# A change to a kernel

A Trainium2 kernel in Tile for eight cores. Each change is traced through the code before it is run; then its result is given, and at the end why.

## The inputs

From the reference program:

~~~python
D_MODEL = 1024
BATCH = 1
SEQ = 1024
DEPTH = 1
SB_HEADS = 8
SB_HEAD_DIM = 128
SB_WIDTH = SB_HEADS * SB_HEAD_DIM
SB_BLOCK = 128
GDN_HEADS = 8
GDN_HEAD_DIM = 128
GDN_WIDTH = GDN_HEADS * GDN_HEAD_DIM
GDN_CONV = 4
GDN_CHUNK = 64
PEER_HEADS = 8
PEER_N_KEYS = 128
PEER_N_EXPERTS = PEER_N_KEYS * PEER_N_KEYS
PEER_D_KEY = 256
PEER_HALF = PEER_D_KEY // 2
PEER_TOPK = 16
PEER_TOKEN_BLOCK = 128
IN_WIDTH = 3 * SB_WIDTH + 3 * GDN_WIDTH + GDN_WIDTH + 2 * GDN_HEADS + 2 * D_MODEL
EPS = 1e-6
kernel_name = "hybrid_stickbreak_gdn_peer_block"
_drawn_inputs = setup_float32
def setup_float32(seed: int = 0) -> dict:
    key = jax.random.key(0)
    ks = jax.random.split(key, 20)
    f32 = jnp.float32
    nrm = lambda k, shape, scale: jax.random.normal(k, shape, f32) * scale
    gain = lambda k, shape: 1.0 + 0.02 * jax.random.normal(k, shape, f32)
    dt = jnp.exp(jax.random.uniform(ks[7], (DEPTH, GDN_HEADS), f32, np.log(1e-3), np.log(1e-1)))
    return {
        "x": jax.random.normal(ks[0], (BATCH, SEQ, D_MODEL), f32),
        "mix_norm_w": gain(ks[1], (DEPTH, D_MODEL)),
        "w_in": nrm(ks[2], (DEPTH, D_MODEL, IN_WIDTH), D_MODEL ** -0.5),
        "sb_q_norm_w": gain(ks[3], (DEPTH, SB_HEAD_DIM)),
        "sb_k_norm_w": gain(ks[4], (DEPTH, SB_HEAD_DIM)),
        "gdn_conv_w": nrm(ks[5], (DEPTH, GDN_CONV, 3 * GDN_WIDTH), GDN_CONV ** -0.5),
        "gdn_a_log": jnp.log(jax.random.uniform(ks[6], (DEPTH, GDN_HEADS), f32, 1.0, 16.0)),
        "gdn_dt_bias": dt + jnp.log(-jnp.expm1(-dt)),
        "gdn_out_norm_w": gain(ks[8], (DEPTH, GDN_HEAD_DIM)),
        "w_branch_sb": nrm(ks[9], (DEPTH, SB_WIDTH, D_MODEL), SB_WIDTH ** -0.5),
        "w_branch_gdn": nrm(ks[10], (DEPTH, GDN_WIDTH, D_MODEL), GDN_WIDTH ** -0.5),
        "w_out": nrm(ks[11], (DEPTH, D_MODEL, D_MODEL), D_MODEL ** -0.5),
        "ffn_norm_w": gain(ks[12], (DEPTH, D_MODEL)),
        "peer_w_q": nrm(ks[13], (DEPTH, D_MODEL, PEER_HEADS * PEER_D_KEY), D_MODEL ** -0.5),
        "peer_keys1": nrm(ks[14], (DEPTH, PEER_HEADS, PEER_N_KEYS, PEER_HALF), PEER_HALF ** -0.5),
        "peer_keys2": nrm(ks[15], (DEPTH, PEER_HEADS, PEER_N_KEYS, PEER_HALF), PEER_HALF ** -0.5),
        "peer_u": nrm(ks[16], (DEPTH, PEER_N_EXPERTS, D_MODEL), D_MODEL ** -0.5),
        "peer_v": nrm(ks[17], (DEPTH, PEER_N_EXPERTS, D_MODEL), PEER_TOPK ** -0.5),
    }
def setup_float32(seed=0):
    import zlib
    import numpy as np
    out = dict(_drawn_inputs(seed))
    spreads = {}
    factors = {'mix_norm_w': 2.896,
     'sb_q_norm_w': 7.777,
     'sb_k_norm_w': 7.49,
     'gdn_out_norm_w': 4.96,
     'ffn_norm_w': 24.874}
    for name, (base, spread) in spreads.items():
        noise = np.random.default_rng([zlib.crc32(name.encode()), seed]).standard_normal(out[name].shape)
        drawn = base * np.exp(spread * noise) if base else spread * noise
        out[name] = __import__('jax').numpy.asarray(drawn.astype(out[name].dtype))
    for name, factor in factors.items():
        out[name] = (out[name] * factor).astype(out[name].dtype)
    return out
def setup_inputs():
    return {k: jnp.asarray(v).astype(jnp.bfloat16) for k, v in setup_float32(0).items()}
~~~

## The kernel

This version passes the check below. Parts that the changes do not touch are left out, as marked.

~~~python
import numpy as np
import ml_dtypes
import concourse.bass as bass
import concourse.tile as tile
from concourse import mybir
from contextlib import ExitStack
F32 = mybir.dt.float32
F32R = mybir.dt.float32r
BF = mybir.dt.bfloat16
I32 = mybir.dt.int32
U32 = mybir.dt.uint32
A = mybir.ActivationFunctionType
ALU = mybir.AluOpType
AX = mybir.AxisListType
ET = mybir.EngineType
S = 1024
D = 1024
P = 128
C = 128
NCH = 8
EPS = 1e-6
GROUPS = [list(range(8))]
HYPER = [(0, 1, 16), (1, 1, 8), (2, 1, 5), (3, 1, 4), (4, 1, 3), (5, 3, 2), (8, 8, 1)]
NCAND = 50
LNEXP = "natural_log_exp_and_others"
def input_shard_spec():
    ax = ("core_a", "core_b", "hbm")
    return {
        "gdn_a_log": (None, ax),
        "gdn_dt_bias": (None, ax),
        "peer_u": (None, ax, None),
        "peer_v": (None, ax, None),
    }
def _consts():
    j = np.arange(P)[:, None]
    i = np.arange(P)[None, :]
    out = [np.eye(P), (j == 0) * np.ones((P, P)), (j == 64) * np.ones((P, P)), (i >= j) * 1.0,
           np.where(j > i, -1.0, 0.0), -np.ones((P, P)), (i > j) * 1.0, np.ones((P, P))]
    for lev in range(7):
        s = 1 << lev
        out.append(((i // (2 * s) == j // (2 * s)) & ((i // s) % 2 == 1) & ((j // s) % 2 == 0)) * 1.0)
    return np.stack(out, 1).astype(ml_dtypes.bfloat16)
class Region:
    def __init__(self, mem, lo, hi):
        self.mem, self.at, self.hi, self.rings = mem, lo * 1024, hi * 1024, {}
    def take(self, shape, dt):
        n = int(np.prod(shape[1:])) * (2 if dt == BF else 4)
        o = self.at
        self.at = (o + n + 31) // 32 * 32
        assert self.at <= self.hi, (self.at, self.hi)
        return o
    def tile(self, shape, dt, name, tag=None, ring=1):
        key = tag or name
        if key not in self.rings:
            self.rings[key] = [[self.take(shape, dt) for _ in range(ring)], 0]
        r = self.rings[key]
        o = r[0][r[1] % len(r[0])]
        r[1] += 1
        return self.mem.tile(shape, dt, name=name, tag=f"{name}_{o}", offset=o)
def kernel(tc, ins, outs, dbg=None):
    nc = tc.nc
    out = outs[0]
    pid = nc.partition_id()
    def dump(name, ap):
        if dbg is not None and name in dbg:
            nc.gpsimd.dma_start(out=dbg[name][tuple(slice(None) for _ in ap.shape)], in_=ap)
    with ExitStack() as top:
        mem = top.enter_context(tc.sbuf_pool(name="mem", bufs=1))
        ps = top.enter_context(tc.psum_pool(name="ps", bufs=8))
        R = lambda lo, hi: Region(mem, lo, hi)
        def bank(dt=F32, n=512):
            return ps.tile([P, n], dt, name="bk", tag="bk")
        def exchange(dst, src, **kw):
            with tc.collective(replica_groups=GROUPS, shared_outs=[dst], sems=1) as cc:
                (sem,) = cc.sems
                inc = cc.remote_dma_broadcast_einops(dst, src, remote_sem=sem, **kw)
                cc.wait_inc(sem, 16, acquire=[dst])
        H = lambda hf: slice(hf * 512, hf * 512 + 512)
        ck = lambda ap: ap.rearrange("p (c t) -> p c t", t=C)
        top.enter_context(tc.manual_schedule(engines={ET.Activation, ET.SP}))
        P0, WD, PR = R(0, 14), R(14, 28), R(28, 62)
        XR = R(152, 198)
        WSC = R(126, 152)
        cst = nc.inline_tensor(_consts())
        cb = P0.tile([P, 15, P], BF, "cb")
        nc.gpsimd.dma_start(out=cb[:], in_=cst[:, :, :])
        smr = P0.tile([P, P], BF, "smr")
        rows = lambda name: ins[name][0, :].rearrange("(k p) -> k p", p=P)
        xr = []
        for t in range(8):
            x_ = XR.tile([P, D], BF, f"xr{t}")
            (nc.sync if t % 2 == 0 else nc.scalar).dma_start(out=x_[:], in_=ins["x"][0, t * P:(t + 1) * P, :])
            xr.append(x_)
            if t == 2:
                nc.sync.dma_start(out=smr[0:8, :], in_=rows("mix_norm_w"))
                nc.sync.dma_start(out=smr[8:16, :], in_=rows("ffn_norm_w"))
                for j in range(3):
                    nc.sync.dma_start(out=smr[16 + 4 * j:20 + 4 * j, :], in_=ins["gdn_conv_w"][0, :, bass.ds(pid * P + j * 1024, P)])
                for j, nm in enumerate(("sb_q_norm_w", "sb_k_norm_w", "gdn_out_norm_w")):
                    nc.sync.dma_start(out=smr[28 + j:29 + j, :], in_=ins[nm][:, :])
        ad_r = P0.tile([P, 2], BF, "ad_r")
        for i, nm in enumerate(("gdn_a_log", "gdn_dt_bias")):
            nc.gpsimd.dma_start(out=ad_r[:, i:i + 1], in_=ins[nm][0:1, 0:1].to_broadcast([P, 1]), allow_slow_non_contiguous=True)
        ab16 = P0.tile([P, 8, 16], BF, "ab16")
        nc.sync.dma_start(out=ab16[:], in_=ins["w_in"][0, :, 7168:7184].rearrange("(k p) c -> p k c", p=P))
        cf = P0.tile([P, 4, P], F32, "cf")
        selr = P0.tile([P, 2, P], F32R, "selr")
        onesr = P0.tile([P, P], F32R, "onesr")
        idf, idb = cf[:, 0, :], cb[:, 0, :]
        ntri, nones, m_strict, onesb = cb[:, 4, :], cb[:, 5, :], cb[:, 6, :], cb[:, 7, :]
        lmask = lambda l: cb[:, 8 + l, :]
        eps = P0.tile([P, 1], F32, "eps")
        one = P0.tile([P, 1], F32, "one")
# ... lines 114 to 116 left out
        def load_w(off):
            raw = WSC.tile([P, 8, P], BF, "wraw", ring=3)
            nc.sync.dma_start(out=raw[:], in_=ins["w_in"][0, :, bass.ds(pid * P + off, P)].rearrange("(k p) c -> p k c", p=P))
            return raw
# ... lines 121 to 123 left out
        WG = R(152, 168)
        def load_wg(n):
            wg = WG.tile([P, 8, 512], BF, "wg", ring=2)
            nc.sync.dma_start(out=wg[:], in_=ins["w_in"][0, :, 7184 + n * 512:7184 + (n + 1) * 512].rearrange("(k p) c -> p k c", p=P))
            return wg
        wgs = [load_wg(0), load_wg(1)]
        nc.vector.tensor_copy(cf[:], cb[:, 0:4, :])
        nc.vector.tensor_copy(selr[:], cf[:, 1:3, :])
        nc.vector.tensor_copy(onesr[:], onesb)
        sm = P0.tile([P, 32], F32, "sm")
# ... lines 134 to 136 left out
        mw, fw = sm[:, 0:8], sm[:, 8:16]
        cw = sm[:, 16:28].rearrange("p (j i) -> p j i", j=3)
        qw, kw_, gow = sm[:, 28:29], sm[:, 29:30], sm[:, 30:31]
        ad = P0.tile([P, 2], F32, "ad")
        nc.vector.tensor_copy(ad[:], ad_r[:])
        vpid = nc.vector.snap(pid)
        ab = P0.tile([P, 8, 2], BF, "ab")
# ... lines 144 to 146 left out
        qws = P0.tile([P, 1], F32, "qws")
        nc.vector.tensor_scalar(out=qws[:], in0=qw, scalar1=P ** -0.5, scalar2=None, op0=ALU.mult)
        nega = P0.tile([P, 1], F32, "nega")
        xoT = P0.tile([P, 8, P], BF, "xoT")
        sgT = WD.tile([P, 16, P], F32, "sgT")
        recvo = WD.tile([P, 8, P], BF, "recvo")
        recvg = WD.tile([P, 8, 2, P], BF, "recvg")
        qn = PR.tile([P, S], F32R, "qn")
        kn = PR.tile([P, S], F32R, "kn")
        vn = PR.tile([P, 8, P], BF, "vn")
        gqk = PR.tile([P, NCH, 2, C], F32, "gqk")
        gv = PR.tile([P, S], F32, "gv")
        sz = PR.tile([P, S], F32, "sz")
        gc = PR.tile([P, S], F32, "gc")
        beta = PR.tile([P, S], F32, "beta")
        nc.scalar.preload_act_table_set(LNEXP)
        XT = R(94, 126)
        xT = XT.tile([P, 8, S], F32R, "xT")
        LG = R(62, 94)
        MS = R(198, 206)
        ssq = P0.tile([P, 8], F32, "ssq")
        rs = P0.tile([P, 8], F32, "rs")
        rsb = MS.tile([P, S], F32, "rsb")
        for t in range(8):
            jk = WSC.tile([P, D], BF, "jk")
# ... lines 172 to 185 left out
        def project(w, hf):
            b = bank()
            for k in range(8):
                nc.tensor.matmul(b[:], lhsT=w[:, k, :], rhs=xT[:, k, H(hf)], start=(k == 0), stop=(k == 7))
            return b
        def scaled_w(off):
            raw = raws.pop(off)
            w = WSC.tile([P, 8, P], F32R, "wsc", ring=3)
            nc.gpsimd.tensor_tensor(out=w[:], in0=raw[:], in1=mw.unsqueeze(2).to_broadcast([P, 8, P]), op=ALU.mult)
            i = order.index(off) + 3
            if i < len(order):
                raws[order[i]] = load_w(order[i])
            return w
        wab = WSC.tile([P, 8, P], F32R, "wsc", ring=3)
        for i in range(2):
            nc.gpsimd.tensor_tensor(out=wab[:, :, i * 64:(i + 1) * 64], in0=ab[:, :, i:i + 1].to_broadcast([P, 8, 64]), in1=mw.unsqueeze(2).to_broadcast([P, 8, 64]), op=ALU.mult)
        ga = XR.tile([P, S], F32, "ga")
        ge = XR.tile([P, S], F32, "ge")
        G = XR.tile([P, S], F32R, "G")
# ... lines 205 to 214 left out
        nc.vector.scalar_tensor_tensor(out=ge[lo, :], in0=ga[lo, :], scalar=0.0, in1=ge[lo, :], op0=ALU.max, op1=ALU.add)
        nc.vector.tensor_scalar(out=G[lo, :], in0=ge[lo, :], scalar1=nega[lo, 0:1], scalar2=None, op0=ALU.mult)
        hTf = WSC.tile([P, 8, P], F32, "hTf")
        hTh = LG.tile([P, 8, P], BF, "hTh")
        hTl = LG.tile([P, 8, P], BF, "hTl")
        GP = R(184, 198)
        rst = MS.tile([P, S], BF, "rst")
# ... lines 222 to 224 left out
        for off, j in ((4096, 1), (3072, 0), (5120, 2)):
            w = scaled_w(off)
            gp = GP.tile([P, S + 4], F32R, "gp")
# ... lines 228 to 239 left out
            dg = GP.tile([P, 4, P], F32R, "dg")
            nc.gpsimd.tensor_tensor(out=dg[:], in0=idf.unsqueeze(1).to_broadcast([P, 4, P]), in1=cw[:, j, :].unsqueeze(2).to_broadcast([P, 4, P]), op=ALU.mult)
            sl = gv if j == 2 else LG.tile([P, S], F32, f"sl{j}")
# ... lines 243 to 255 left out
        nc.gpsimd.tensor_tensor(out=hTf[:], in0=hTf[:], in1=mw.unsqueeze(2).to_broadcast([P, 8, P]), op=ALU.mult)
        nc.gpsimd.tensor_copy(hTh[:], hTf[:])
        nc.gpsimd.tensor_tensor(out=hTl[:], in0=hTf[:], in1=hTh[:], op=ALU.subtract)
        for n in range(4):
            wg = wgs[n]
            b = bank()
            for i in range(4):
                for k in range(8):
                    nc.tensor.matmul(b[:, i * P:(i + 1) * P], lhsT=wg[:, k, i * P:(i + 1) * P], rhs=hTh[:, k, :], start=(k == 0), stop=False)
                    nc.tensor.matmul(b[:, i * P:(i + 1) * P], lhsT=wg[:, k, i * P:(i + 1) * P], rhs=hTl[:, k, :], start=False, stop=(k == 7))
            if n < 2:
                wgs.append(load_wg(n + 2))
            nc.scalar.activation(out=sgT[:, n * 4:n * 4 + 4, :].rearrange("p a t -> p (a t)"), in_=b[:], func=A.Sigmoid)
        nc.scalar.preload_act_table_set(LNEXP)
        def normed(src, dst, wcol, scale_in, view=lambda a: a):
            sq = LG.tile([P, S], F32R, "sq")
            nc.scalar.activation(out=sq[:], in_=src, func=A.Square)
            r = LG.tile([P, S], F32, "rr", ring=2)
            for hf in range(2):
                b = bank()
                nc.tensor.matmul(b[:], lhsT=onesr[:], rhs=sq[:, H(hf)], start=True, stop=True)
                nc.scalar.activation(out=r[:, H(hf)], in_=b[:], func=A.Ln, scale=scale_in, bias=eps[:])
            nc.scalar.activation(out=r[:], in_=r[:], func=A.Exp, scale=-0.5)
            nc.vector.scalar_tensor_tensor(out=dst, in0=view(src), scalar=wcol, in1=view(r[:]), op0=ALU.mult, op1=ALU.mult)
        def sb_proj(off):
            w = scaled_w(off)
            raw = LG.tile([P, S], F32, "qraw", ring=2) if off < 2048 else MS.tile([P, S], BF, "vT", tag="rst")
            for hf in range(2):
                b = project(w, hf)
                nc.vector.tensor_tensor(out=raw[:, H(hf)], in0=b[:], in1=rsb[:, H(hf)], op=ALU.mult)
            return raw
        PB = R(152, 198)
        cols = PB.tile([P, 4, 8], F32, "cols")
        gb = PB.tile([16, C], F32, "gb")
# ... lines 290 to 300 left out
        DT = PB.tile([P, 8, C], F32, "DT")
# ... lines 302 to 304 left out
        DTb = PB.tile([P, 8, C], F32, "DTb")
        nc.vector.tensor_tensor(out=DTb[:], in0=DT[:], in1=ck(beta[:]), op=ALU.mult)
        nc.gpsimd.tensor_tensor(out=DT[:], in0=DT[:], in1=cf[:, 3, :].unsqueeze(1).to_broadcast([P, 8, C]), op=ALU.mult)
        egr = PB.tile([P, 8, C], F32, "egr")
        nc.scalar.activation(out=egr[:], in_=ck(gc[:]), func=A.Exp)
        qe = PB.tile([P, 8, C], F32, "qe")
        nc.gpsimd.tensor_tensor(out=qe[:], in0=gqk[:, :, 1, :], in1=egr[:], op=ALU.mult)
        att = PB.tile([P, 8, C], F32, "att")
        nlt = PB.tile([P, 8, C], BF, "nlt")
        kbe = PB.tile([P, 8, P], F32, "kbe")
        kwt = PB.tile([P, 8, P], F32, "kwt")
        vb = PB.tile([P, 8, P], F32, "vb")
        def gdn_pair(c2):
            cs = slice(c2 * 2, c2 * 2 + 2)
            b = bank()
            for i in range(2):
                c = c2 * 2 + i
                nc.tensor.matmul(b[:, i * 256:(i + 1) * 256], lhsT=gqk[:, c, 0, :], rhs=gqk[:, c, :, :], start=True, stop=True)
            bv = b[:].rearrange("p (c q t) -> p c q t", c=2, q=2)
            nc.vector.scalar_tensor_tensor(out=nlt[:, cs, :], in0=bv[:, :, 0, :], scalar=-1.0, in1=DTb[:, cs, :], op0=ALU.mult, op1=ALU.mult)
            nc.vector.tensor_tensor(out=att[:, cs, :], in0=bv[:, :, 1, :], in1=DT[:, cs, :], op=ALU.mult)
        def gdn_nat(c2):
            b = bank()
            for i in range(2):
                c = c2 * 2 + i
                nc.tensor.transpose(b[:, i * 256:i * 256 + P], gqk[:, c, 0, :], idf)
                nc.tensor.transpose(b[:, i * 256 + P:(i + 1) * 256], gv[:, c * C:(c + 1) * C], idf)
            for i in range(2):
                c = c2 * 2 + i
                kk, vv = b[:, i * 256:i * 256 + P], b[:, i * 256 + P:(i + 1) * 256]
                nc.vector.tensor_scalar(out=kbe[:, c, :], in0=kk, scalar1=cols[:, 2, c:c + 1], scalar2=None, op0=ALU.mult)
                nc.scalar.mul(out=kwt[:, c, :], in_=kk, mul=DT[:, c, C - 1:C])
                nc.scalar.mul(out=vb[:, c, :], in_=vv, mul=cols[:, 1, c:c + 1])
# ... lines 338 to 349 left out
        osb = PBS.tile([P, S], BF, "osb")
        geo = lambda c, j: (max(512 * c, P * j), 512 * (c + 1) - max(512 * c, P * j))
        sbs, zs_, obs, as_ = {}, {}, {}, {}
        region_b = tc.manual_schedule(engines={ET.PE, ET.DVE, ET.Pool})
        region_b.__enter__()
        def z_mm(c, j):
            t0, n = geo(c, j)
            z = zs_[c, j] = bank()
            nc.tensor.matmul(z[:, :n], lhsT=kn[:, j * P:(j + 1) * P], rhs=qn[:, t0:t0 + n], start=True, stop=True)
        def z_clip(c, j):
            t0, n = geo(c, j)
            zc = MS2.tile([P, 512], F32, "zc", ring=2)
            nc.vector.tensor_scalar(out=zc[:, :n], in0=zs_[c, j][:, :n], scalar1=40.0, scalar2=None, op0=ALU.min)
            zs_[c, j] = zc
        def z_logs(c, j):
            t0, n = geo(c, j)
            zc = zs_[c, j]
            e = PBS.tile([P, 512], F32, "sbe", ring=2)
            nc.scalar.activation(out=e[:, :n], in_=zc[:, :n], func=A.Exp)
            nc.scalar.activation(out=e[:, :n], in_=e[:, :n], func=A.Ln, bias=one[:])
            sp = PBS.tile([P, n], BF, f"sp{c}{j}")
            m = PBS.tile([P, n], BF, f"ms{c}{j}")
            nc.gpsimd.tensor_tensor(out=m[:], in0=zc[:, :n], in1=e[:, :n], op=ALU.subtract)
            o = 0
            if t0 == P * j:
                nc.gpsimd.tensor_tensor(out=sp[:, :P], in0=e[:, :P], in1=m_strict, op=ALU.mult)
                o = P
            if n > o:
                nc.gpsimd.tensor_copy(sp[:, o:n], e[:, o:n])
            sbs[c, j] = (sp, m)
        def p_sum(c, j):
# ... lines 381 to 389 left out
            a = as_[c, j] = MS2.tile([P, 512], BF, "sba", ring=2)
# ... lines 391 to 393 left out
        def p_out(c, j):
            nj = 4 * c + 4
            if j == 0:
                obs[c] = bank()
            t0, n = geo(c, j)
            nc.tensor.matmul(obs[c][:, t0 - 512 * c:], lhsT=vn[:, j, :], rhs=as_[c, j][:, :n], start=(j == 0), stop=(j == nj - 1))
            if j == nj - 1:
                nc.vector.tensor_copy(osb[:, H(c)], obs[c][:])
        elast = PB.tile([P, 8, 1], F32, "elast")
# ... lines 403 to 405 left out
        def masked(g, l, eng):
            nls[g, l] = nl = PB.tile([P, 4, C], BF, f"nl{g}", ring=2)
            eng.tensor_tensor(out=nl[:], in0=nlt[:, g * 4:g * 4 + 4, :], in1=lmask(l).unsqueeze(1).to_broadcast([P, 4, C]), op=ALU.mult)
        def solve_init(g):
            masked(g, 0, nc.vector)
            TTs[g] = PB.tile([P, 4, C], BF, f"TT{g}")
            nc.vector.tensor_tensor(out=TTs[g][:], in0=nls[g, 0][:], in1=idb.unsqueeze(1).to_broadcast([P, 4, C]), op=ALU.add)
            tps[g], ttps[g] = bank(), bank()
            for i in range(4):
                nc.tensor.matmul(tps[g][:, i * C:(i + 1) * C], lhsT=TTs[g][:, i, :], rhs=idb, start=(i == 0), stop=True, skip_group_check=True)
            nc.tensor.matmul(ttps[g][:], lhsT=idb, rhs=flat(TTs[g]), start=True, stop=True, skip_group_check=True)
            Ts[g] = PB.tile([P, 4, C], BF, f"T{g}")
            nc.scalar.copy(flat(Ts[g]), tps[g][:])
        for g in range(2):
            solve_init(g)
        for g in range(2):
            masked(g, 1, nc.vector)
        zl = [(c, j) for c in range(2) for j in range(4 * c + 4)]
        z_mm(*zl[0])
        for l in range(1, 7):
            k0, k1 = zl[2 * l - 2], zl[2 * l - 1]
            Aa = {}
            z_mm(*k1)
            z_clip(*k0)
            z_logs(*k0)
            for g in range(2):
# ... lines 432 to 434 left out
                Aa[g] = PB.tile([P, 4, C], BF, f"Aa{g}")
                nc.vector.tensor_copy(flat(Aa[g]), ap_[:])
            z_clip(*k1)
            if l < 6:
                for g in range(2):
                    masked(g, l + 1, nc.gpsimd if g else nc.vector)
                z_mm(*zl[2 * l])
            for g in range(2):
                for i in range(4):
                    nc.tensor.matmul(ttps[g][:, i * C:(i + 1) * C], lhsT=Aa[g][:, i, :], rhs=TTs[g][:, i, :], start=False, stop=True, skip_group_check=True)
                if l < 6:
                    for i in range(4):
                        nc.tensor.matmul(tps[g][:, i * C:(i + 1) * C], lhsT=TTs[g][:, i, :], rhs=Aa[g][:, i, :], start=False, stop=True, skip_group_check=True)
                    TTs[g] = PB.tile([P, 4, C], BF, f"TT{g}")
                    nc.vector.tensor_copy(flat(TTs[g]), ttps[g][:])
                    Ts[g] = PB.tile([P, 4, C], BF, f"T{g}")
                    nc.scalar.copy(flat(Ts[g]), tps[g][:])
            z_logs(*k1)
        psteps = [(c, j) for c in range(2) for j in range(4 * c + 4)]
        sums, outs_ = list(psteps), list(psteps)
        def do_sum():
            if sums:
                p_sum(*sums.pop(0))
        def do_out():
            if outs_ and (not sums or outs_[0] < sums[0]):
                p_out(*outs_.pop(0))
        TTf = PB.tile([P, 8, C], F32, "TTf", tag="DTb")
        nkc = PB.tile([P, 8, C], F32, "nkc", tag="egr")
# ... lines 463 to 473 left out
        oT = PB.tile([P, S], F32, "oT", tag="DT")
        sq = PR.tile([P, S], F32R, "sqo", tag="gc")
        r = PR.tile([P, S], F32, "ro", tag="beta")
        og = PB.tile([P, 2, S], BF, "og", tag="kbe")
        def gdn_out(h):
            n = h.stop - h.start
            nc.scalar.activation(out=sq[:, h], in_=oT[:, h], func=A.Square)
            b = bank()
            nc.tensor.matmul(b[:, :n], lhsT=onesr[:], rhs=sq[:, h], start=True, stop=True)
            nc.scalar.activation(out=r[:, h], in_=b[:, :n], func=A.Ln, scale=1.0 / P, bias=eps[:])
            nc.scalar.activation(out=r[:, h], in_=r[:, h], func=A.Exp, scale=-0.5)
            nc.vector.tensor_tensor(out=r[:, h], in0=r[:, h], in1=sz[:, h], op=ALU.mult)
            nc.vector.scalar_tensor_tensor(out=oT[:, h], in0=oT[:, h], scalar=gow, in1=r[:, h], op0=ALU.mult, op1=ALU.mult)
            nc.scalar.copy(og[:, 0, h], oT[:, h])
            nc.vector.tensor_tensor(out=og[:, 1, h], in0=oT[:, h], in1=og[:, 0, h], op=ALU.subtract)
        st = None
        for c in range(8):
# ... lines 491 to 495 left out
            vnew = PB.tile([P, P], F32, "vnew", ring=2)
# ... lines 497 to 501 left out
            if c < 7:
                sb_ = bank()
                nc.tensor.matmul(sb_[:, :P], lhsT=kwt[:, c, :], rhs=vnew[:], start=True, stop=True)
                st2 = MS2.tile([P, P], F32, "st2", ring=2)
# ... lines 506 to 514 left out
            if c == 4:
                gdn_out(slice(0, 512))
            if c == 6:
                gdn_out(slice(512, 768))
            if c < 7:
                st = st2
        while sums or outs_:
            do_sum()
            do_out()
        gdn_out(slice(768, 1024))
        dump("osb", osb[:])
        dump("oT", oT[:])
        region_b.__exit__(None, None, None)
        nc.scalar.preload_act_table_set(LNEXP)
        exchange(recvo[:], osb[:], rearrange="R p (S t) -> S p R t")
        exchange(recvg[:], og[:], rearrange="R p a (S t) -> S p R a t")
        WBR = R(94, 126)
        wbs = WBR.tile([P, 8, D], BF, "wbs")
        wbg = WBR.tile([P, 8, D], BF, "wbg")
# ... lines 534 to 536 left out
        WOR = R(126, 146)
        wo = WOR.tile([P, 8, D], BF, "wo")
        wload(nc.sync, wo[:], "w_out")
        keysT = WOR.tile([P, 8, 2, P], BF, "keysT")
        KR = R(146, 150)
        krs = []
        for nm in ("peer_keys1", "peer_keys2"):
            kr = KR.tile([P, 8, P], BF, "kr", ring=2)
            nc.sync.dma_start(out=kr[:], in_=ins[nm][0].rearrange("h n d -> n h d"))
            krs.append(kr)
        U = R(62, 94)
        uT = U.tile([P, 8, 2048], BF, "uT")
        UR = R(198, 206)
        for j in range(16):
            ur = UR.tile([P, D], BF, "ur", ring=4)
            nc.sync.dma_start(out=ur[:], in_=ins["peer_u"][0, j * P:(j + 1) * P, :])
            b = bank(BF, 1024)
            for k in range(8):
                nc.tensor.transpose(b[:, k * P:(k + 1) * P], ur[:, k * P:(k + 1) * P], idb)
            dst, src = uT[:, :, j * P:(j + 1) * P], b[:].rearrange("p (k e) -> p k e", k=8)
            if j % 2:
                nc.scalar.copy(dst, src)
            else:
                nc.vector.tensor_copy(dst, src)
        WQ = R(152, 184)
        wqs = [WQ.tile([P, 8, 512], BF, f"wq{q4}") for q4 in range(4)]
        for q4 in range(4):
            nc.sync.dma_start(out=wqs[q4][:], in_=ins["peer_w_q"][0][:, q4 * 512:(q4 + 1) * 512].rearrange("(k p) c -> p k c", p=P))
        HA = R(28, 44)
        hall = HA.tile([P, 2, 8, 8, 64], BF, "hall")
        PD1, PD2 = R(44, 62), R(184, 198)
        mT = PD1.tile([P, 8, P], F32, "mT")
        mh = PD1.tile([P, 8, P], BF, "mh")
        ml = PD1.tile([P, 8, P], BF, "ml")
        x2T = R(22, 26).tile([P, 8, P], F32, "x2T")
        bks = {}
        for src, w, parts in ((0, wbs, 1), (1, wbg, 2)):
            for g in range(2):
# ... lines 575 to 585 left out
                else:
                    t_ = PD1.tile([P, 4, P], F32, "mt", tag=f"mt{g}")
# ... lines 588 to 590 left out
                    nc.vector.tensor_tensor(out=ml[:, ks, :], in0=mT[:, ks, :], in1=mh[:, ks, :], op=ALU.subtract)
        dump("mT", mT[:])
        sq2 = PD2.tile([P, 8, P], BF, "sq2")
        for g in range(2):
# ... lines 595 to 607 left out
        for sd in range(2):
            b3 = bank(BF, 1024)
            for h in range(8):
                nc.tensor.transpose(b3[:, h * P:(h + 1) * P], krs[sd][:, h, :], idb)
            nc.vector.tensor_copy(keysT[:, :, sd, :], b3[:].rearrange("p (h n) -> p h n", h=8))
        rs2 = PD2.tile([P, P], F32, "rs2")
        nc.scalar.activation(out=rs2[:], in_=b[:, :P], func=A.Ln, scale=1.0 / D, bias=eps[:])
        nc.scalar.activation(out=rs2[:], in_=rs2[:], func=A.Exp, scale=-0.5)
        h2T = PD1.tile([P, 8, P], F32, "h2T", tag="mT")
        hh = PD1.tile([P, 2, 8, 64], BF, "hh")
        hl = PD2.tile([P, 2, 8, 64], BF, "hl")
        for k in range(8):
            nc.vector.scalar_tensor_tensor(out=h2T[:, k, :], in0=x2T[:, k, :], scalar=fw[:, k:k + 1], in1=rs2[:], op0=ALU.mult, op1=ALU.mult)
        for f in range(2):
            hs = h2T[:, :, f * 64:(f + 1) * 64]
            nc.scalar.copy(hh[:, f], hs)
            exchange(hall[:, f], hh[:, f], repeat="R p k t -> S p R k t")
            nc.vector.tensor_tensor(out=hl[:, f], in0=hs, in1=hh[:, f], op=ALU.subtract)
        SC = R(14, 22).tile([P, 16, P], F32, "SC")
        for g in range(4):
            b = bank()
            for i in range(4):
                cs = slice(i * P, (i + 1) * P)
                bv = b[:, i * P:(i + 1) * P]
                for k in range(8):
                    nc.tensor.matmul(bv, lhsT=wqs[g][:, k, cs], rhs=hh[:, :, k, :], start=(k == 0), stop=False)
                    nc.tensor.matmul(bv, lhsT=wqs[g][:, k, cs], rhs=hl[:, :, k, :], start=False, stop=(k == 7))
            qh = PD2.tile([P, 512], BF, "qh", ring=2)
            ql = PD2.tile([P, 512], BF, "ql", ring=2)
            nc.scalar.copy(qh[:], b[:])
            nc.vector.tensor_tensor(out=ql[:], in0=b[:], in1=qh[:], op=ALU.subtract)
            b2 = bank()
            for i in range(4):
                row = g * 4 + i
                for a, qq in ((0, qh), (1, ql)):
                    nc.tensor.matmul(b2[:, i * P:(i + 1) * P], lhsT=qq[:, i * P:(i + 1) * P], rhs=keysT[:, row // 2, row % 2, :], start=(a == 0), stop=(a == 1))
            nc.scalar.copy(SC[:, g * 4:g * 4 + 4, :].rearrange("p a n -> p (a n)"), b2[:])
        dump("SC", SC[:])
        GAR = R(94, 126)
        GA = GAR.tile([P, 16, 2, 8, 64], BF, "GA")
        def act_tile(f, j):
            b = bank()
            for k in range(8):
                nc.tensor.matmul(b[:], lhsT=uT[:, k, j * P:(j + 1) * P], rhs=hall[:, f, :, k, :], start=(k == 0), stop=(k == 7))
            nc.scalar.activation(out=GA[:, j, f].rearrange("p r t -> p (r t)"), in_=b[:], func=A.Gelu)
        acts = [(f, j) for f in range(2) for j in range(16)]
        top.enter_context(tc.manual_schedule(engines={ET.PE, ET.DVE}))
# ... lines 655 to 657 left out
        TK = R(126, 142)
        v16 = TK.tile([P, 16, 16], F32, "v16")
        i16 = TK.tile([P, 16, 16], U32, "i16")
        for row in range(16):
            s2 = TK.tile([P, P], F32, "s2", ring=2)
# ... lines 663 to 667 left out
        idx = TK.tile([P, 8, 2, 16], F32, "idx")
# ... lines 669 to 671 left out
        cand = TK.tile([P, 8, NCAND], F32, "cand")
        pay = TK.tile([P, 8, NCAND], F32, "pay")
# ... lines 674 to 680 left out
        topv = TK.tile([P, 8, 16], F32, "topv")
        for h in range(8):
            c2 = TK.tile([P, NCAND], F32, "c2", ring=2)
# ... lines 684 to 687 left out
        sel = TK.tile([P, 8, NCAND], F32, "sel")
        nc.vector.tensor_tensor(out=sel[:], in0=cand[:], in1=bc(topv[:, :, 15:16]), op=ALU.is_ge)
        gt = TK.tile([P, 8, NCAND], F32, "gt")
# ... lines 691 to 693 left out
        zs = TK.tile([P, 8], F32, "zs")
# ... lines 695 to 697 left out
        gi = TK.tile([P, 8, NCAND], I32, "gi")
        nc.vector.tensor_scalar(out=gi[:], in0=gt[:], scalar1=float(2 ** 20 - 1), scalar2=None, op0=ALU.mult)
        g1 = TK.tile([P, 8, NCAND], I32, "g1")
        g0 = TK.tile([P, 8, NCAND], I32, "g0")
        nc.vector.tensor_scalar(out=g1[:], in0=gi[:], scalar1=10, scalar2=None, op0=ALU.logical_shift_right)
        nc.vector.tensor_scalar(out=g0[:], in0=gi[:], scalar1=1023, scalar2=None, op0=ALU.bitwise_and)
        SG = R(14, 22)
        ex = SG.tile([P, 2, 8, 16], F32, "ex")
        for f, g_ in ((0, g1), (1, g0)):
            key = TK.tile([P, 8, NCAND], F32, "key", tag=("gt", "gi")[f])
            nc.vector.scalar_tensor_tensor(out=key[:], in0=pay[:], scalar=1024.0, in1=g_[:], op0=ALU.mult, op1=ALU.add)
            nc.vector.scalar_tensor_tensor(out=key[:], in0=key[:], scalar=1.0, in1=sel[:], op0=ALU.add, op1=ALU.mult)
            for h in range(8):
                c2 = TK.tile([P, NCAND], F32, "c2", ring=2)
# ... lines 712 to 714 left out
        exi = SG.tile([P, 2, P], I32, "exi")
        nc.vector.tensor_scalar(out=exi[:], in0=ex[:].rearrange("p f h k -> p f (h k)"), scalar1=-1.0, scalar2=None, op0=ALU.add)
        ti = SG.tile([P, 4, P], I32, "ti")
# ... lines 718 to 720 left out
        tf = SG.tile([P, 3, P], F32, "tf")
# ... lines 722 to 727 left out
        eT = SG.tile([P, 3, P], BF, "eT")
# ... lines 729 to 734 left out
        for j in range(16):
            vj = (V1 if j < 9 else V2).tile([P, D], BF, f"v{j}")
            nc.sync.dma_start(out=vj[:], in_=ins["peer_v"][0, j * P:(j + 1) * P, :])
            vt.append(vj)
        IO = R(146, 150)
        iot = IO.tile([P, P, 16], BF, "iot")
        nc.gpsimd.iota(iot[:], pattern=[[1, P], [0, 16]], base=0, channel_multiplier=0, allow_small_or_imprecise_dtypes=True)
        OHR = R(126, 142)
        WSR = R(198, 206)
        WRR = R(152, 184)
        wr = [WRR.tile([P, 8, 16, 32], BF, f"wr{q}") for q in range(4)]
        FR, PRR, FO = R(62, 70), R(70, 78), R(28, 44)
        FIN = (R(78, 94), R(126, 142))
        rest = list(acts[NA2:])
        def onehots(u):
            tq = slice(u * 16, u * 16 + 16)
            oh = [OHR.tile([P, P, 16], BF, f"oh{e}", ring=2) for e in range(2)]
            for e in range(2):
                nc.vector.tensor_tensor(out=oh[e][:], in0=iot[:], in1=eT[:, e, tq].unsqueeze(1).to_broadcast([P, P, 16]), op=ALU.is_equal)
            nc.vector.tensor_tensor(out=oh[0][:], in0=oh[0][:], in1=eT[:, 2, tq].unsqueeze(1).to_broadcast([P, P, 16]), op=ALU.mult)
            return oh
        def scatter(u, oh, ws):
            for t4 in range(4):
                b = bank()
                for i in range(4):
                    t = t4 * 4 + i
                    nc.tensor.matmul(b[:, i * P:(i + 1) * P], lhsT=oh[1][:, :, t], rhs=oh[0][:, :, t], start=True, stop=True)
                o = (u % 2) * 16 + t4 * 4
                nc.scalar.copy(ws[:, :, o:o + 4], b[:].rearrange("p (t e) -> p e t", t=4))
        def weigh(q):
            f, t0 = q // 2, (q % 2) * 32
            for j in range(16):
                g_ = GA[:, j, f, :, t0:t0 + 32]
                nc.vector.tensor_tensor(out=g_, in0=g_, in1=wr[q][:, :, j, :], op=ALU.mult)
        def scatter_half(u, ws, fill):
            oh = onehots(u)
            fill()
            scatter(u, oh, ws)
            if u % 2:
                q = u // 2
                exchange(wr[q][:], ws[:], rearrange="R p (S j) t -> S p R j t")
        def partial(q, d2, part):
            f, t0 = q // 2, (q % 2) * 32
            b = bank()
            for dd in range(2):
                d = d2 * 2 + dd
                for j in range(16):
                    nc.tensor.matmul(b[:, dd * 256:(dd + 1) * 256], lhsT=vt[j][:, d * P:(d + 1) * P], rhs=GA[:, j, f, :, t0:t0 + 32], start=(j == 0), stop=(j == 15))
            nc.scalar.copy(part[:, d2 * 2:d2 * 2 + 2, :].rearrange("p a t -> p (a t)"), b[:])
        def send(part):
            prec = PRR.tile([P, 8, 8, 32], BF, "prec", ring=2)
            exchange(prec[:], part[:], rearrange="R p k (S t) -> S p R k t")
            return prec
        def finish(q, prec):
# ... lines 789 to 791 left out
            fo = FO.tile([P, 8, 32], BF, "fo", ring=2)
# ... lines 793 to 796 left out
            ft = FO.tile([32, D], BF, "ft", ring=2)
            nc.scalar.copy(ft[:], b[0:32, :])
            fin = FIN[q % 2].tile([32, 8, D], BF, "fin")
            exchange(fin[:], ft[:], repeat="R p d -> S p R d")
            nc.sync.dma_start(out=out[0].rearrange("(r q i) d -> q i r d", q=4, i=32)[q], in_=fin[:])
        def some_acts():
            for _ in range(2):
                act_tile(*rest.pop(0))
        for q in range(2):
            ws = WSR.tile([P, P, 32], BF, "ws")
# ... lines 807 to 811 left out
        for q in range(4):
            part = FR.tile([P, 8, 256], BF, "part", ring=2)
            if q < 2:
                ws = WSR.tile([P, P, 32], BF, "ws")
# ... lines 816 to 830 left out
~~~

## The check

Each version is built for the chip and then run in the instruction-level simulator with its race detector on. The run must end, and the outputs must be finite and agree with the reference within bounds. A version can fail by a data race, a semaphore race, a deadlock, NaN or inf, wrong values, a read of memory that it has not written, or a refusal by the build. The simulator fills memory that was never written with NaN and refuses most reads of bytes that still belong to an earlier tile. Tile gives a tile its slot at its first write; tiles of one tag take their slots in the order in which the code first writes them, while other ready work may be reordered; a deadlock over slots is found when the kernel is built.

## Change 1, to the kernel above

~~~diff
--- before.py
+++ after.py
@@ -83,15 +83,15 @@
         WSC = R(126, 152)
         cst = nc.inline_tensor(_consts())
         cb = P0.tile([P, 15, P], BF, "cb")
-        nc.gpsimd.dma_start(out=cb[:], in_=cst[:, :, :])
+        nc.sync.dma_start(out=cb[:], in_=cst[:, :, :])
         smr = P0.tile([P, P], BF, "smr")
         rows = lambda name: ins[name][0, :].rearrange("(k p) -> k p", p=P)
         xr = []
         for t in range(8):
             x_ = XR.tile([P, D], BF, f"xr{t}")
-            (nc.sync if t % 2 == 0 else nc.scalar).dma_start(out=x_[:], in_=ins["x"][0, t * P:(t + 1) * P, :])
+            (nc.sync if t % 2 == 1 else nc.scalar).dma_start(out=x_[:], in_=ins["x"][0, t * P:(t + 1) * P, :])
             xr.append(x_)
-            if t == 2:
+            if t == 3:
                 nc.sync.dma_start(out=smr[0:8, :], in_=rows("mix_norm_w"))
                 nc.sync.dma_start(out=smr[8:16, :], in_=rows("ffn_norm_w"))
                 for j in range(3):
@@ -121,12 +121,6 @@
         order = [4096, 3072, 5120, 6144, 0, 1024, 2048]
         for off in order[:3]:
             raws[off] = load_w(off)
-        WG = R(152, 168)
-        def load_wg(n):
-            wg = WG.tile([P, 8, 512], BF, "wg", ring=2)
-            nc.sync.dma_start(out=wg[:], in_=ins["w_in"][0, :, 7184 + n * 512:7184 + (n + 1) * 512].rearrange("(k p) c -> p k c", p=P))
-            return wg
-        wgs = [load_wg(0), load_wg(1)]
         nc.vector.tensor_copy(cf[:], cb[:, 0:4, :])
         nc.vector.tensor_copy(selr[:], cf[:, 1:3, :])
         nc.vector.tensor_copy(onesr[:], onesb)
@@ -154,7 +148,7 @@
         qn = PR.tile([P, S], F32R, "qn")
         kn = PR.tile([P, S], F32R, "kn")
         vn = PR.tile([P, 8, P], BF, "vn")
-        gqk = PR.tile([P, NCH, 2, C], F32, "gqk")
+        gqk = PR.tile([P, NCH, 2, C], F32R, "gqk")
         gv = PR.tile([P, S], F32, "gv")
         sz = PR.tile([P, S], F32, "sz")
         gc = PR.tile([P, S], F32, "gc")
@@ -215,8 +209,9 @@
         nc.vector.scalar_tensor_tensor(out=ge[lo, :], in0=ga[lo, :], scalar=0.0, in1=ge[lo, :], op0=ALU.max, op1=ALU.add)
         nc.vector.tensor_scalar(out=G[lo, :], in0=ge[lo, :], scalar1=nega[lo, 0:1], scalar2=None, op0=ALU.mult)
         hTf = WSC.tile([P, 8, P], F32, "hTf")
-        hTh = LG.tile([P, 8, P], BF, "hTh")
-        hTl = LG.tile([P, 8, P], BF, "hTl")
+        HT = R(24, 28)
+        hTh = HT.tile([P, 8, P], BF, "hTh")
+        hTl = HT.tile([P, 8, P], BF, "hTl")
         GP = R(184, 198)
         rst = MS.tile([P, S], BF, "rst")
         nc.gpsimd.memset(rst[:], 1.0)
@@ -256,16 +251,6 @@
         nc.gpsimd.tensor_tensor(out=hTf[:], in0=hTf[:], in1=mw.unsqueeze(2).to_broadcast([P, 8, P]), op=ALU.mult)
         nc.gpsimd.tensor_copy(hTh[:], hTf[:])
         nc.gpsimd.tensor_tensor(out=hTl[:], in0=hTf[:], in1=hTh[:], op=ALU.subtract)
-        for n in range(4):
-            wg = wgs[n]
-            b = bank()
-            for i in range(4):
-                for k in range(8):
-                    nc.tensor.matmul(b[:, i * P:(i + 1) * P], lhsT=wg[:, k, i * P:(i + 1) * P], rhs=hTh[:, k, :], start=(k == 0), stop=False)
-                    nc.tensor.matmul(b[:, i * P:(i + 1) * P], lhsT=wg[:, k, i * P:(i + 1) * P], rhs=hTl[:, k, :], start=False, stop=(k == 7))
-            if n < 2:
-                wgs.append(load_wg(n + 2))
-            nc.scalar.activation(out=sgT[:, n * 4:n * 4 + 4, :].rearrange("p a t -> p (a t)"), in_=b[:], func=A.Sigmoid)
         nc.scalar.preload_act_table_set(LNEXP)
         def normed(src, dst, wcol, scale_in, view=lambda a: a):
             sq = LG.tile([P, S], F32R, "sq")
@@ -308,7 +293,7 @@
         egr = PB.tile([P, 8, C], F32, "egr")
         nc.scalar.activation(out=egr[:], in_=ck(gc[:]), func=A.Exp)
         qe = PB.tile([P, 8, C], F32, "qe")
-        nc.gpsimd.tensor_tensor(out=qe[:], in0=gqk[:, :, 1, :], in1=egr[:], op=ALU.mult)
+        nc.gpsimd.tensor_tensor(out=qe[:], in0=gqk[:, :, 1, :].bitcast(F32), in1=egr[:], op=ALU.mult)
         att = PB.tile([P, 8, C], F32, "att")
         nlt = PB.tile([P, 8, C], BF, "nlt")
         kbe = PB.tile([P, 8, P], F32, "kbe")
@@ -327,7 +312,7 @@
             b = bank()
             for i in range(2):
                 c = c2 * 2 + i
-                nc.tensor.transpose(b[:, i * 256:i * 256 + P], gqk[:, c, 0, :], idf)
+                nc.tensor.transpose(b[:, i * 256:i * 256 + P], gqk[:, c, 0, :].bitcast(F32), idf)
                 nc.tensor.transpose(b[:, i * 256 + P:(i + 1) * 256], gv[:, c * C:(c + 1) * C], idf)
             for i in range(2):
                 c = c2 * 2 + i
@@ -350,7 +335,8 @@
         osb = PBS.tile([P, S], BF, "osb")
         geo = lambda c, j: (max(512 * c, P * j), 512 * (c + 1) - max(512 * c, P * j))
         sbs, zs_, obs, as_ = {}, {}, {}, {}
-        region_b = tc.manual_schedule(engines={ET.PE, ET.DVE, ET.Pool})
+        top.enter_context(tc.manual_schedule(engines={ET.PE, ET.DVE}))
+        region_b = tc.manual_schedule(engines={ET.Pool})
         region_b.__enter__()
         def z_mm(c, j):
             t0, n = geo(c, j)
@@ -416,6 +402,22 @@
             nc.tensor.matmul(ttps[g][:], lhsT=idb, rhs=flat(TTs[g]), start=True, stop=True, skip_group_check=True)
             Ts[g] = PB.tile([P, 4, C], BF, f"T{g}")
             nc.scalar.copy(flat(Ts[g]), tps[g][:])
+        WG = R(62, 94)
+        wgs = []
+        for n in range(4):
+            wg = WG.tile([P, 8, 512], BF, f"wg{n}")
+            nc.sync.dma_start(out=wg[:], in_=ins["w_in"][0, :, 7184 + n * 512:7184 + (n + 1) * 512].rearrange("(k p) c -> p k c", p=P))
+            wgs.append(wg)
+        gate_mm = [(n, i, k, a) for n in range(4) for i in range(4) for k in range(8) for a in range(2)]
+        gbk = {}
+        def gates(m):
+            for _ in range(min(m, len(gate_mm))):
+                n, i, k, a = gate_mm.pop(0)
+                if (i, k, a) == (0, 0, 0):
+                    gbk[n] = bank()
+                nc.tensor.matmul(gbk[n][:, i * P:(i + 1) * P], lhsT=wgs[n][:, k, i * P:(i + 1) * P], rhs=(hTh, hTl)[a][:, k, :], start=(k == 0 and a == 0), stop=(k == 7 and a == 1))
+                if (i, k, a) == (3, 7, 1):
+                    nc.scalar.copy(sgT[:, n * 4:n * 4 + 4, :].rearrange("p a t -> p (a t)"), gbk[n][:])
         for g in range(2):
             solve_init(g)
         for g in range(2):
@@ -425,7 +427,6 @@
         for l in range(1, 7):
             k0, k1 = zl[2 * l - 2], zl[2 * l - 1]
             Aa = {}
-            z_mm(*k1)
             z_clip(*k0)
             z_logs(*k0)
             for g in range(2):
@@ -434,11 +435,12 @@
                     nc.tensor.matmul(ap_[:, i * C:(i + 1) * C], lhsT=nls[g, l][:, i, :], rhs=Ts[g][:, i, :], start=(i == 0), stop=True, skip_group_check=True)
                 Aa[g] = PB.tile([P, 4, C], BF, f"Aa{g}")
                 nc.vector.tensor_copy(flat(Aa[g]), ap_[:])
+            z_mm(*k1)
+            gates(20)
             z_clip(*k1)
             if l < 6:
                 for g in range(2):
                     masked(g, l + 1, nc.gpsimd if g else nc.vector)
-                z_mm(*zl[2 * l])
             for g in range(2):
                 for i in range(4):
                     nc.tensor.matmul(ttps[g][:, i * C:(i + 1) * C], lhsT=Aa[g][:, i, :], rhs=TTs[g][:, i, :], start=False, stop=True, skip_group_check=True)
@@ -449,7 +451,11 @@
                     nc.vector.tensor_copy(flat(TTs[g]), ttps[g][:])
                     Ts[g] = PB.tile([P, 4, C], BF, f"T{g}")
                     nc.scalar.copy(flat(Ts[g]), tps[g][:])
+            if l < 6:
+                z_mm(*zl[2 * l])
+            gates(24)
             z_logs(*k1)
+        assert not gate_mm
         psteps = [(c, j) for c in range(2) for j in range(4 * c + 4)]
         sums, outs_ = list(psteps), list(psteps)
         def do_sum():
@@ -482,6 +488,7 @@
             nc.tensor.matmul(b[:, :n], lhsT=onesr[:], rhs=sq[:, h], start=True, stop=True)
             nc.scalar.activation(out=r[:, h], in_=b[:, :n], func=A.Ln, scale=1.0 / P, bias=eps[:])
             nc.scalar.activation(out=r[:, h], in_=r[:, h], func=A.Exp, scale=-0.5)
+        def gdn_out2(h):
             nc.vector.tensor_tensor(out=r[:, h], in0=r[:, h], in1=sz[:, h], op=ALU.mult)
             nc.vector.scalar_tensor_tensor(out=oT[:, h], in0=oT[:, h], scalar=gow, in1=r[:, h], op0=ALU.mult, op1=ALU.mult)
             nc.scalar.copy(og[:, 0, h], oT[:, h])
@@ -512,19 +519,21 @@
             do_out()
             if c % 4 != 3:
                 do_sum()
-            if c == 4:
-                gdn_out(slice(0, 512))
-            if c == 6:
-                gdn_out(slice(512, 768))
+            if c in (5, 6):
+                gdn_out((slice(0, 512), slice(512, 768))[c - 5])
+            if c in (6, 7):
+                gdn_out2((slice(0, 512), slice(512, 768))[c - 6])
             if c < 7:
                 st = st2
         while sums or outs_:
             do_sum()
             do_out()
         gdn_out(slice(768, 1024))
+        gdn_out2(slice(768, 1024))
         dump("osb", osb[:])
         dump("oT", oT[:])
         region_b.__exit__(None, None, None)
+        nc.scalar.activation(out=sgT[:], in_=sgT[:], func=A.Sigmoid)
         nc.scalar.preload_act_table_set(LNEXP)
         exchange(recvo[:], osb[:], rearrange="R p (S t) -> S p R t")
         exchange(recvg[:], og[:], rearrange="R p a (S t) -> S p R a t")
@@ -547,20 +556,31 @@
         U = R(62, 94)
         uT = U.tile([P, 8, 2048], BF, "uT")
         UR = R(198, 206)
-        for j in range(16):
-            ur = UR.tile([P, D], BF, "ur", ring=4)
-            nc.sync.dma_start(out=ur[:], in_=ins["peer_u"][0, j * P:(j + 1) * P, :])
-            b = bank(BF, 1024)
-            for k in range(8):
-                nc.tensor.transpose(b[:, k * P:(k + 1) * P], ur[:, k * P:(k + 1) * P], idb)
-            dst, src = uT[:, :, j * P:(j + 1) * P], b[:].rearrange("p (k e) -> p k e", k=8)
-            if j % 2:
-                nc.scalar.copy(dst, src)
-            else:
-                nc.vector.tensor_copy(dst, src)
+        urs = []
+        def u_load():
+            j = len(urs)
+            if j < 16:
+                ur = UR.tile([P, D], BF, "ur", ring=4)
+                nc.sync.dma_start(out=ur[:], in_=ins["peer_u"][0, j * P:(j + 1) * P, :])
+                urs.append(ur)
+        for _ in range(4):
+            u_load()
+        u_done = [0]
+        def u_steps(m, eng=None):
+            for j in range(u_done[0], u_done[0] + m):
+                b = bank(BF, 1024)
+                for k in range(8):
+                    nc.tensor.transpose(b[:, k * P:(k + 1) * P], urs[j][:, k * P:(k + 1) * P], idb)
+                dst, src = uT[:, :, j * P:(j + 1) * P], b[:].rearrange("p (k e) -> p k e", k=8)
+                if eng == "act" or (eng is None and j % 2):
+                    nc.scalar.copy(dst, src)
+                else:
+                    nc.vector.tensor_copy(dst, src)
+                u_load()
+            u_done[0] += m
         WQ = R(152, 184)
         wqs = [WQ.tile([P, 8, 512], BF, f"wq{q4}") for q4 in range(4)]
-        for q4 in range(4):
+        for q4 in range(2):
             nc.sync.dma_start(out=wqs[q4][:], in_=ins["peer_w_q"][0][:, q4 * 512:(q4 + 1) * 512].rearrange("(k p) c -> p k c", p=P))
         HA = R(28, 44)
         hall = HA.tile([P, 2, 8, 8, 64], BF, "hall")
@@ -571,6 +591,10 @@
         x2T = R(22, 26).tile([P, 8, P], F32, "x2T")
         bks = {}
         for src, w, parts in ((0, wbs, 1), (1, wbg, 2)):
+            if src:
+                u_steps(4)
+                for q4 in range(2, 4):
+                    nc.sync.dma_start(out=wqs[q4][:], in_=ins["peer_w_q"][0][:, q4 * 512:(q4 + 1) * 512].rearrange("(k p) c -> p k c", p=P))
             for g in range(2):
                 b = bank()
                 for i in range(4):
@@ -590,6 +614,7 @@
                     nc.scalar.copy(mh[:, ks, :], mT[:, ks, :])
                     nc.vector.tensor_tensor(out=ml[:, ks, :], in0=mT[:, ks, :], in1=mh[:, ks, :], op=ALU.subtract)
         dump("mT", mT[:])
+        u_steps(2)
         sq2 = PD2.tile([P, 8, P], BF, "sq2")
         for g in range(2):
             b = bank()
@@ -605,43 +630,54 @@
         b = bank()
         for k in range(8):
             nc.tensor.matmul(b[:, :P], lhsT=onesb, rhs=sq2[:, k, :], start=(k == 0), stop=(k == 7))
+        rs2 = PD2.tile([P, P], F32, "rs2")
+        nc.scalar.activation(out=rs2[:], in_=b[:, :P], func=A.Ln, scale=1.0 / D, bias=eps[:])
+        nc.scalar.activation(out=rs2[:], in_=rs2[:], func=A.Exp, scale=-0.5)
+        x2w = PD1.tile([P, 8, P], F32, "x2w", tag="mT")
+        h2T = PD1.tile([P, 8, P], F32, "h2T")
+        hh = PD1.tile([P, 2, 8, 64], BF, "hh")
+        hl = PD2.tile([P, 2, 8, 64], BF, "hl")
+        nc.vector.tensor_tensor(out=x2w[:], in0=x2T[:], in1=fw.unsqueeze(2).to_broadcast([P, 8, P]), op=ALU.mult)
         for sd in range(2):
             b3 = bank(BF, 1024)
             for h in range(8):
                 nc.tensor.transpose(b3[:, h * P:(h + 1) * P], krs[sd][:, h, :], idb)
-            nc.vector.tensor_copy(keysT[:, :, sd, :], b3[:].rearrange("p (h n) -> p h n", h=8))
-        rs2 = PD2.tile([P, P], F32, "rs2")
-        nc.scalar.activation(out=rs2[:], in_=b[:, :P], func=A.Ln, scale=1.0 / D, bias=eps[:])
-        nc.scalar.activation(out=rs2[:], in_=rs2[:], func=A.Exp, scale=-0.5)
-        h2T = PD1.tile([P, 8, P], F32, "h2T", tag="mT")
-        hh = PD1.tile([P, 2, 8, 64], BF, "hh")
-        hl = PD2.tile([P, 2, 8, 64], BF, "hl")
-        for k in range(8):
-            nc.vector.scalar_tensor_tensor(out=h2T[:, k, :], in0=x2T[:, k, :], scalar=fw[:, k:k + 1], in1=rs2[:], op0=ALU.mult, op1=ALU.mult)
+            nc.scalar.copy(keysT[:, :, sd, :], b3[:].rearrange("p (h n) -> p h n", h=8))
+        u_steps(3, "act")
+        tk = lambda ap, f: ap[:, :, f * 64:(f + 1) * 64]
+        rsf = lambda f: rs2[:, f * 64:(f + 1) * 64].unsqueeze(1).to_broadcast([P, 8, 64])
         for f in range(2):
-            hs = h2T[:, :, f * 64:(f + 1) * 64]
-            nc.scalar.copy(hh[:, f], hs)
+            nc.vector.tensor_tensor(out=hh[:, f], in0=tk(x2w, f), in1=rsf(f), op=ALU.mult)
             exchange(hall[:, f], hh[:, f], repeat="R p k t -> S p R k t")
-            nc.vector.tensor_tensor(out=hl[:, f], in0=hs, in1=hh[:, f], op=ALU.subtract)
+        for f in range(2):
+            nc.vector.tensor_tensor(out=tk(h2T, f), in0=tk(x2w, f), in1=rsf(f), op=ALU.mult)
+        for f in range(2):
+            nc.vector.tensor_tensor(out=hl[:, f], in0=tk(h2T, f), in1=hh[:, f], op=ALU.subtract)
         SC = R(14, 22).tile([P, 16, P], F32, "SC")
+        qq = []
+        def score(g):
+            b2 = bank()
+            for i in range(4):
+                row = g * 4 + i
+                for a in range(2):
+                    nc.tensor.matmul(b2[:, i * P:(i + 1) * P], lhsT=qq[g][a][:, i * P:(i + 1) * P], rhs=keysT[:, row // 2, row % 2, :], start=(a == 0), stop=(a == 1))
+            nc.scalar.copy(SC[:, g * 4:g * 4 + 4, :].rearrange("p a n -> p (a n)"), b2[:])
         for g in range(4):
             b = bank()
             for i in range(4):
-                cs = slice(i * P, (i + 1) * P)
-                bv = b[:, i * P:(i + 1) * P]
-                for k in range(8):
-                    nc.tensor.matmul(bv, lhsT=wqs[g][:, k, cs], rhs=hh[:, :, k, :], start=(k == 0), stop=False)
-                    nc.tensor.matmul(bv, lhsT=wqs[g][:, k, cs], rhs=hl[:, :, k, :], start=False, stop=(k == 7))
+                for a, hx in ((0, hh), (1, hl)):
+                    for k in range(8):
+                        nc.tensor.matmul(b[:, i * P:(i + 1) * P], lhsT=wqs[g][:, k, i * P:(i + 1) * P], rhs=hx[:, :, k, :], start=(k == 0 and a == 0), stop=(k == 7 and a == 1))
             qh = PD2.tile([P, 512], BF, "qh", ring=2)
             ql = PD2.tile([P, 512], BF, "ql", ring=2)
             nc.scalar.copy(qh[:], b[:])
             nc.vector.tensor_tensor(out=ql[:], in0=b[:], in1=qh[:], op=ALU.subtract)
-            b2 = bank()
-            for i in range(4):
-                row = g * 4 + i
-                for a, qq in ((0, qh), (1, ql)):
-                    nc.tensor.matmul(b2[:, i * P:(i + 1) * P], lhsT=qq[:, i * P:(i + 1) * P], rhs=keysT[:, row // 2, row % 2, :], start=(a == 0), stop=(a == 1))
-            nc.scalar.copy(SC[:, g * 4:g * 4 + 4, :].rearrange("p a n -> p (a n)"), b2[:])
+            qq.append((qh, ql))
+            if g:
+                score(g - 1)
+        u_steps(4, "act")
+        score(3)
+        u_steps(3, "act")
         dump("SC", SC[:])
         GAR = R(94, 126)
         GA = GAR.tile([P, 16, 2, 8, 64], BF, "GA")
@@ -651,7 +687,6 @@
                 nc.tensor.matmul(b[:], lhsT=uT[:, k, j * P:(j + 1) * P], rhs=hall[:, f, :, k, :], start=(k == 0), stop=(k == 7))
             nc.scalar.activation(out=GA[:, j, f].rearrange("p r t -> p (r t)"), in_=b[:], func=A.Gelu)
         acts = [(f, j) for f in range(2) for j in range(16)]
-        top.enter_context(tc.manual_schedule(engines={ET.PE, ET.DVE}))
         NA1, NA2 = 14, 24
         for f, j in acts[:NA1]:
             act_tile(f, j)
~~~

### Trace

1. Hunks in order.
- `cb` moves from the gpsimd queue to sync; the `x` loads swap parity; the `smr` rows follow t == 3.
- `load_wg` at R(152,168) goes.
- `gqk` becomes F32R.
- `hTh`/`hTl` move from LG to `HT = R(24, 28)`.
- The gate loop with its Sigmoid goes.
- Two `.bitcast(F32)` reads of `gqk` appear.
- PE and DVE are put under manual scheduling to the end; `region_b` keeps Pool only.
- `WG = R(62, 94)`, `gates(m)` and one open bank `gbk[n]` appear; `z_mm` calls move.
- `gdn_out` is split in two.
- One Sigmoid runs in place over `sgT`.
- `ur`/`uT` work is cut into `u_steps`; `wqs` loads are split in two pairs.
- `x2w` (tag mT) and an own `h2T` in PD1; `hh` is made on DVE; `keysT` copies go to ACT.
- The score loop is skewed by one through `qq`.
- The later manual_schedule line goes.

2. Opening loads. `cb`, eight `xr` tiles and the `smr` rows are still each written once by the same bytes. Odd t is now on sync, and t == 3 is odd, so only issue times change; Tile's semaphores follow the tiles. Closed.

3. `hTh`/`hTl` at 24..28 KiB: what else lives there? WD starts at 14 KiB: `sgT` is 16·128·4 = 8192 B (14..22), `recvo` 2048 B (22..24), `recvg` 4096 B (24..28). The two tiles (2048 B each) lie exactly on `recvg`. Its first write is `exchange(recvg[:], ...)`, after the last gate matmul in the code. Other cores write `recvg`, so could one write while this core still reads `hTl`? The exchange names `shared_outs=[dst]`, and a collective has ready signals that its peers wait for, so a peer's write follows this core's release of the bytes. `wr` and `GA` regions depend on the same protocol. `x2T` at 22..26 comes later still. Closed.

4. `gqk` as F32R. `gdn_pair` uses `lhsT=gqk[:, c, 0, :], rhs=gqk[:, c, :, :]`: both operands are F32R and the output is 256 fp32 columns of a bank. Size stays 4 bytes per element, so PR is unmoved. The transpose reads `gqk` as F32 with `idf` F32 into an F32 bank; dtypes agree. The `qe` multiply on Pool reads SBUF as F32. The writer of `gqk` is among the omitted lines; an output written under the tile's dtype is F32R, as `qn` and `kn` are. Rounding: the product `bv[:, :, 0, :]` goes into the BF tile `nlt` anyway, and `bv[:, :, 1, :]` into `att`, comparable with the scores from `qn`/`kn`. No fault shows.

5. `WG` space and neighbours. Four tiles of 8·512·2 = 8192 B make 32768 B = 62..94 exactly, so the assert holds. They lie over LG (`sl0`, `sl1`, `sq`, `rr`, `qraw`). Those are written and read by the projections before this point, and the sync DMAs come afterwards in sync's manual order, so each waits on releases that do not need it. Could `PBS` lie there too? Its range is among the omitted lines; it needs 2·9216 + 4096 + 2048 = 24576 B, and nothing printed puts it in 62..94. `uT` takes 62..94 only from `u_steps`, after the gates. No failure can be drawn from this.

6. `gates` by hand. The list is 4·4·8·2 = 256 entries; the loop pops 6·(20+24) = 264 at most, so `assert not gate_mm` holds. Trip l = 1: entries 0..19 start `gbk[0]`, cover i = 0 (16 matmuls) and four of i = 1; then 24 more reach 44. In l = 2, 44..63 finish bank 0 at (3,7,1) and the copy is issued; the next 24 open `gbk[1]`. In l = 6 the list stands at 220; 20 and then 16 remain, closing `gbk[3]`. Per bank, `start` is set at (k=0, a=0) of each i. By the Trainium skill's PSUM page a start clears the bits of the whole bank but not data, and each i is finished before the next starts, so finished columns keep their sums. The solver matmuls that fall between use other banks.

7. Can eight banks be exhausted? Held: `tps` ×2, `ttps` ×2, the open `gbk` = 5. The two `ap_` banks make 7 with z of k0 at most 8; z k0 is freed by `z_clip(*k0)`, the first DVE step of the trip, depending only on earlier work. Next `z_mm(*k1)` needs one, freed by the clip or by the `Aa` copies. At a rollover the finished `gbk` waits for an ACT copy, which stands in ACT order after `z_logs(*k0)` and before `z_logs(*k1)`, needing only earlier work. After clip k1 the next z takes a bank. All of PE, DVE, ACT and Pool run in code order here, and that order itself never needs more than eight. No cycle.

8. Moved `z_mm`. k0 of trip l is zl[2l-2]: trip 1 uses the call before the loop; trip 4 uses zl[6], issued at the end of trip 3; trip 6 uses zl[10] from trip 5. k1 is issued before `z_clip(*k1)` each time. Every z is written before its read.

9. `gdn_out` split. c = 5 gives columns 0..511 (chunks 0..3), c = 6 columns 512..767 (chunks 4, 5), both later than or equal to their former points. `gdn_out2` follows at c = 6 with index 0 and c = 7 with index 1, and the last quarter gets both. `r` is written before out2 multiplies it; `og` is complete before its exchange.

10. Sigmoid. All 16 blocks of `sgT` hold the raw sums after four copies; the in-place call covers [P,16,P], and `preload_act_table_set(LNEXP)` follows. The values equal the former ones. Consumers come after.

11. `u_steps`: 4 + 2 + 3 + 4 + 3 = 16, all before the first `act_tile`. Four `ur` loads precede; step j loads j + 4 into the slot whose transposes were just issued, and `u_load` stops at 16. Sync holds `ur` 4..7 ahead of `wqs[2..3]`; these wait on PE transposes of steps 0..3, placed after the src 0 matmuls, which need neither. `wqs[2]` is first read by the projection g = 2. No cycle.

12. PD1, in bytes: mT 4096, mh 2048, ml 2048, mt0 + mt1 2·2048, h2T 4096, hh 2048 = 18432; the limit is 18·1024 = 18432. It fits with nothing left, and the assert allows equality. An unprinted PD1 tile would overflow, but none is shown. `x2w` reuses mT's bytes after `ml`'s subtraction, in DVE order.

13. `hh`, `hl`: `hh` is the bf16 rounding of x2w·rs2, `h2T` the fp32 product, `hl` the difference. Shapes are [P,8,64] throughout, with `rsf` broadcast on axis 1. The multiply order (x·fw)·rs2 is kept.

14. Scores. `qh`/`ql` have ring 2: g = 2 takes g = 0's slot, whose last reader `score(0)` was issued at g = 1; `score(3)` closes. `keysT` is filled by ACT before. Groups run a then k, start at (0,0), stop at (7,1): correct.

15. Weighing: no fault was found. The riskiest accesses are the full PD1 and `WG` over LG; the byte sum of step 12 and the order of step 5 close them as far as printed. The F32R rounding is the remaining doubt on values. The forecast is a pass.

Verdict before the run: it passes the check (chance of passing: 85 in 100).

### Result

The version passed the check.

## Why change 1 passed

A near version deadlocked:

~~~text
concourse.bass_interp.DeadlockException: Deadlock detected!
Tile ur_1716 (needed by I-1717, InstDMACopy from kernel.py::562) is waiting for a slot of tag 'ur_204800' of pool 'mem' (bufs=1); all of that tag's slots are held by ur_1708.
If the tiles on a line above must be live at the same time, raise bufs= for their tag or give some of them another tag.
If tiles on the same bytes must be live at the same time, give one of them other bytes, for example with offset= or a larger ring window.
Core 0, ins I-1719, InstDMACopy from kernel.py::562 deadlocked waiting for instruction I-1717, InstDMACopy from kernel.py::562 to start in instruction I-1719
[cut]
~~~

From that version to this one:

~~~diff
--- before.py
+++ after.py
@@ -558,8 +558,12 @@
         UR = R(198, 206)
         urs = []
-        for j in range(16):
-            ur = UR.tile([P, D], BF, "ur", ring=4)
-            nc.sync.dma_start(out=ur[:], in_=ins["peer_u"][0, j * P:(j + 1) * P, :])
-            urs.append(ur)
+        def u_load():
+            j = len(urs)
+            if j < 16:
+                ur = UR.tile([P, D], BF, "ur", ring=4)
+                nc.sync.dma_start(out=ur[:], in_=ins["peer_u"][0, j * P:(j + 1) * P, :])
+                urs.append(ur)
+        for _ in range(4):
+            u_load()
         u_done = [0]
         def u_steps(m, eng=None):
@@ -573,8 +577,9 @@
                 else:
                     nc.vector.tensor_copy(dst, src)
+                u_load()
             u_done[0] += m
         WQ = R(152, 184)
         wqs = [WQ.tile([P, 8, 512], BF, f"wq{q4}") for q4 in range(4)]
-        for q4 in range(4):
+        for q4 in range(2):
             nc.sync.dma_start(out=wqs[q4][:], in_=ins["peer_w_q"][0][:, q4 * 512:(q4 + 1) * 512].rearrange("(k p) c -> p k c", p=P))
         HA = R(28, 44)
@@ -589,4 +594,6 @@
             if src:
                 u_steps(4)
+                for q4 in range(2, 4):
+                    nc.sync.dma_start(out=wqs[q4][:], in_=ins["peer_w_q"][0][:, q4 * 512:(q4 + 1) * 512].rearrange("(k p) c -> p k c", p=P))
             for g in range(2):
                 b = bank()
~~~

The riskiest place is the sync queue, which runs in code order: `manual_schedule(engines={ET.Activation, ET.SP})` covers it, and PE is manual too. The `ur` ring has four slots, so load j waits for the transposes of step j − 4.

The near version put all 16 `ur` loads ahead of the four `wqs` loads. Calls `u_steps(4)`, `u_steps(2)` and `u_steps(3, "act")` cover steps 0 to 8, which frees loads up to j = 12. Load 13 needs step 9. That step is in `u_steps(4, "act")`, after the projection loop whose matmuls read `wqs[g]`. On PE, step 9 therefore stands behind matmuls that need the `wqs` loads, and on sync those loads stand behind load 13: a cycle.

The message fits. Offset 204800 is 198·1024 + 2048, the second slot, used by j = 1, 5, 9 and 13; ids 1708 and 1716 are four loads apart at two ids each. So `ur_1716` is likely j = 13, waiting on j = 9. I-1719, likely j = 14, waits for I-1717 to start.

In this version `u_load()` is called inside `u_steps`, after step j's transposes, so load 13 is queued only then. All four `wqs` loads precede load 8. The earlier kernel's transposes stood in the load loop and did not wait on `wqs`. The deciding rule is from code and message.

On a chip. No chip run of this version is shown, and a pass in the simulator leaves that open.

The trace in hindsight. The forecast was right. Step 11 decided it: "step j loads j + 4 into the slot whose transposes were just issued" is the property the near version lacked. It tested only `ur` 4..7 against `wqs[2..3]`. It did not note that steps 9 to 15 follow projections reading `wqs`, where the near version's cycle closed at load 13.

Step 3 is false in "`wr` and `GA` regions depend on the same protocol": `wr` is an exchange destination, but `GA` is written by this core's `nc.scalar.activation` and `nc.vector.tensor_tensor`, and no exchange names it as destination.

Step 15 puts the main risk on PD1 and `WG`; the near run shows it lay in the sync order. The sum of 18432 bytes recounts. Steps 4 and 5 left doubts on F32R rounding and on the unprinted range of `PBS`; the pass settles both for the simulator.

To carry over. When loads into a small ring are queued ahead of other loads on a code-ordered DMA queue, find which consumer step frees each ring slot and check that no instruction before that step on its engine needs a load queued later.
